# A change to a kernel

A Trainium2 kernel in raw Bass. Each change is traced through the code before it is run; then its result is given, and at the end why.

## The inputs

From the reference program:

~~~python
D_MODEL = 1024
BATCH = 1
SEQ = 512
DEPTH = 2
N_MIXERS = 2
QK_DIM = 64
V_DIM = 2 * QK_DIM
N_HEADS = D_MODEL // V_DIM
ROPE_DIM = QK_DIM // 4
ROPE_THETA = 500000.0
Q_BLOCK = 128
POOL_WINDOWS = (2, 4, 8, 16)
N_POOL_GROUPS = len(POOL_WINDOWS)
POOL_GROUP = D_MODEL // N_POOL_GROUPS
D_FF = 4 * D_MODEL
EPS = 1e-6
LAMBDA_STD = 0.1
kernel_name = "hybrid_diffattn_multiscale_pool_encoder"
_drawn_inputs = setup_inputs
def setup_inputs(seed: int = 0) -> dict:
    key = jax.random.key(seed)
    ks = jax.random.split(key, 20)
    n_attn = (DEPTH + N_MIXERS - 1) // N_MIXERS
    n_pool = DEPTH // N_MIXERS
    f32 = jnp.float32
    nrm = lambda k, shape, s: jax.random.normal(k, shape, f32) * s
    x = jax.random.normal(ks[0], (BATCH, SEQ, D_MODEL), f32)
    offsets = jax.random.randint(ks[1], (BATCH, 1), 0, 4096, dtype=jnp.int32)
    positions = (offsets + jnp.arange(SEQ, dtype=jnp.int32)[None, :]).astype(jnp.int32)
    return {
        "x": x,
        "positions": positions,
        "norm_mix": 1.0 + nrm(ks[2], (DEPTH, D_MODEL), 0.05),
        "norm_mlp": 1.0 + nrm(ks[3], (DEPTH, D_MODEL), 0.05),
        "attn_w_qkv": nrm(ks[4], (n_attn, D_MODEL, 3 * D_MODEL), D_MODEL ** -0.5),
        "attn_w_o": nrm(ks[5], (n_attn, N_HEADS * V_DIM, D_MODEL), (N_HEADS * V_DIM) ** -0.5),
        "attn_q_gain": 1.0 + nrm(ks[6], (n_attn, QK_DIM), 0.05),
        "attn_k_gain": 1.0 + nrm(ks[7], (n_attn, QK_DIM), 0.05),
        "attn_lam_q1": nrm(ks[8], (n_attn, QK_DIM), LAMBDA_STD),
        "attn_lam_k1": nrm(ks[9], (n_attn, QK_DIM), LAMBDA_STD),
        "attn_lam_q2": nrm(ks[10], (n_attn, QK_DIM), LAMBDA_STD),
        "attn_lam_k2": nrm(ks[11], (n_attn, QK_DIM), LAMBDA_STD),
        "attn_sub_gain": 1.0 + nrm(ks[12], (n_attn, V_DIM), 0.05),
        "pool_w": nrm(ks[13], (n_pool, N_POOL_GROUPS, POOL_GROUP, POOL_GROUP), POOL_GROUP ** -0.5),
        "pool_scale": 0.5 + nrm(ks[14], (n_pool, D_MODEL), 0.05),
        "mlp_w1": nrm(ks[15], (DEPTH, D_MODEL, D_FF), D_MODEL ** -0.5),
        "mlp_w2": nrm(ks[16], (DEPTH, D_FF, D_MODEL), D_FF ** -0.5),
    }
def setup_inputs(seed=0):
    import zlib
    import numpy as np
    out = dict(_drawn_inputs(seed))
    spreads = {}
    factors = {'attn_lam_k1': 8.0, 'attn_lam_q2': 8.0}
    for name, (base, spread) in spreads.items():
        noise = np.random.default_rng([zlib.crc32(name.encode()), seed]).standard_normal(out[name].shape)
        drawn = base * np.exp(spread * noise) if base else spread * noise
        out[name] = __import__('jax').numpy.asarray(drawn.astype(out[name].dtype))
    for name, factor in factors.items():
        out[name] = (out[name] * factor).astype(out[name].dtype)
    return out
~~~

## The kernel

This version passes the check below. Parts that the changes do not touch are left out, as marked.

~~~python
import math
from contextlib import ExitStack
import numpy as np
import concourse.bass as bass
from concourse import mybir
F32 = mybir.dt.float32
F32R = mybir.dt.float32r
I32 = mybir.dt.int32
ALU = mybir.AluOpType
ACT = mybir.ActivationFunctionType
AX = mybir.AxisListType
P = 128
D = 1024
S = 512
DFF = 4096
QK = 64
VD = 128
NH = D // VD
# ... lines 19 to 27 left out
BANK = 512
SLAB = 8 * BANK
PIECE = SLAB // 4
FB = 512
NB = DFF // FB
CH = FB // P
# ... lines 34 to 52 left out
def filler_steps():
    at = {(u // 2, u % 2): u * 11 // 16 for u in range(2 * F_V)}
    at |= {(F_V + u // 2, u % 2): 11 + u * 7 // 8 for u in range(2 * (F_Y - F_V))}
    for f in range(F_Y, F_END):
        at |= {(f, u): step for u, (step, _) in enumerate(W_O_PARTS[f - F_Y])}
# ... lines 58 to 76 left out
SIDE_NO = {(what, n): k for k, (_, what, n) in enumerate(SIDE)}
# ... lines 78 to 87 left out
NP = len(PRODUCTS)
P1, P7, P6, P5, P2, P3, P4 = range(NP)
PRODUCT_BANK = (4, 6, 0, 2, 4, 6, 2)
BANK_FREED = {P2: P1, P3: P7, P4: P5}
# ... lines 92 to 96 left out
PLAIN_HOME = {B11: 0, B12: 1, B21: 2, B22: 3}
PIECES = (B11, B12, B21, B22)
PIECE_FREED = {B11: P1, B12: P7, B21: P2, B22: P3}
# ... lines 100 to 102 left out
UNITS = ((0, 0), (1, 0), (2, 0), (3, 0), (2, 1), (3, 1), (0, 1), (1, 1))
NU = len(UNITS)
SUM_HOME = {(0, 0): P2, (1, 0): P4, (1, 1): P1, (0, 1): P3}
# ... lines 106 to 114 left out
def y_at(b):
    return before_block(b, 2 * NP, NU)
def w2_at(b):
    return before_block(b, NP, len(PLAIN_ORDER))
def u_at(b):
    return before_block(b, len(U_ORDER), CH)
# ... lines 121 to 124 left out
def build_trunk(nc, x, positions, norm_mix, norm_mlp, w_qkv, w_o, q_gain, k_gain, lam_q1, lam_k1,
                lam_q2, lam_k2, sub_gain, pool_w, pool_scale, w1, w2, out):
    ctx = ExitStack()
    with ctx:
# ... lines 129 to 167 left out
        u_raw, u_hi, s_raw, s_hi, a11_lo = inside(
            qk_region, ("u_raw", [P, CH, S], F32), ("u_hi", [P, CH, S], F32R), ("s_raw", [P, 4, 2, HALF_T], F32),
            ("s_hi", [P, 3, 2, HALF_T], F32R), ("a11_lo", [P, 2, HALF_T], F32R))
        u_lo, _, s_lo = inside(qk_region, ("u_lo", [P, CH, S], F32R), ("u_hi_again", [P, CH, S], F32R),
# ... lines 172 to 175 left out
        (val0,) = inside(v_region, ("val0", [P, 2, NT, BANK], F32R))
        (x_nat,) = inside(v_region, ("x_nat", [P, NT, D], F32))
        acc = inside(v_region, *[(f"acc{i}", [P, 2, BANK], F32) for i in range(NP)])
        late = v_region + NP * 4 * 1024
        t_shape = [P, 2, BANK]
# ... lines 181 to 189 left out
        b_hi = inside(w_at[1], *[(f"b_hi{k}", t_shape, F32R) for k in range(4)])
        w2_raw = dict(zip(PIECES, lb)) | {T3: lb[1], T1: lt1, T2: lt2, T4: lt4}
        w2_lo = dict(zip(PIECES, lb_lo)) | {T3: lb_lo[1], T1: lt1_lo, T2: lt2_lo, T4: lt4_lo}
        early, later = slice(0, HALF_T), slice(HALF_T, S)
        u_part = {A11: u_raw[:, 0:2, early], "A21": u_raw[:, 0:2, later], A12: u_raw[:, 2:4, early],
                  A22: u_raw[:, 2:4, later]} | {n: s_raw[:, k, :, :] for k, n in enumerate(S_ORDER)}
        u_part_hi = {A11: u_hi[:, 0:2, early], S3: u_hi[:, 0:2, later], A12: u_hi[:, 2:4, early],
                     A22: u_hi[:, 2:4, later], S1: s_hi[:, 0, :, :], S2: s_hi[:, 1, :, :], S4: s_hi[:, 2, :, :]}
        u_part_lo = {A11: a11_lo[:], A12: u_lo[:, 2:4, early], A22: u_lo[:, 2:4, later]}
        u_part_lo |= {n: s_lo[:, k, :, :] for k, n in enumerate(S_ORDER)}
# ... lines 200 to 214 left out
        (val1,) = inside(x_region, ("val1", [P, 2, NT, BANK], F32R))
# ... lines 216 to 248 left out
        pair = [ctx.enter_context(nc.psum_tensor(f"pair{k}", [P, 2, BANK], F32)) for k in range(2)]
        bank = [pair[k // 2][:, k % 2, :] for k in range(4)]
        bank += [ctx.enter_context(nc.psum_tensor(f"bank{k}", [P, BANK], F32)) for k in range(4, 8)]
# ... lines 252 to 263 left out
        stored = [sem(f"stored{k}") for k in range(4)]
# ... lines 265 to 309 left out
        y_ready = sem("y_ready")
        y_added = sem("y_added")
# ... lines 312 to 322 left out
        xo_added = sem("xo_added")
# ... lines 324 to 355 left out
        def sum_part(unit):
            t, nh = unit
            return acc[SUM_HOME[t // 2, nh]][:, t % 2, :]
# ... lines 359 to 362 left out
        def reach(t):
            b0, b1 = max(t * P - PAD, 0), min(t * P + P + PAD, S)
            c0 = b0 - (t * P - PAD)
            return b0, b1, slice(c0, c0 + b1 - b0)
        def turn_dst(what, n):
# ... lines 368 to 371 left out
            return qkT_hi[n % 2][:, "qk".index(what), :], qkT_lo[n % 2][:, "qk".index(what), :]
# ... lines 373 to 380 left out
        def piece(slab, k):
            if slab < WO0:
                n0 = PROJ[slab][0] * D + PROJ[slab][1] * BANK
                return w_qkv.rearrange("(c p) n -> p c n", p=P)[:, 2 * k:2 * k + 2, n0:n0 + BANK]
# ... lines 385 to 391 left out
        def w2_piece(b, n):
            layer, j = divmod(b, NB)
            f0 = j * FB + (int(n[1]) - 1) * 2 * P
            n0 = (int(n[2]) - 1) * BANK
            return w2[layer][f0:f0 + 2 * P, n0:n0 + BANK].rearrange("(k p) n -> p k n", p=P)
        block = ctx.enter_context(nc.Block())
        @block.sync
        def _(sp):
            xv = x.rearrange("a (t p) d -> p (a t) d", p=P)
            for t in range(NT):
                sp.dma_start(x_nat[:, t, :], xv[:, t, :]).then_inc(x_loaded[t], 16)
                sp.dma_start(raw[t][:].rearrange("p (a b) -> p a b", a=2), piece(0, t)).then_inc(raw_loaded[t], 16)
            def load(slab, k, src, width=PIECE):
                sp.wait_ge(w_lo_done, slab * 4 + (k - 3))
                dst = raw[k][:, 0:width]
                if len(src.shape) == 3:
                    dst = dst.rearrange("p (a b) -> p a b", a=src.shape[1])
                sp.dma_start(dst, src).then_inc(raw_loaded[k], 16)
            for s in range(1, MLP0):
                for k in range(4):
                    load(s, k, piece(s, k))
            def load_w1(b, ks):
                for k in ks:
                    load(w1_slab(b), k, w1_piece(b, k))
            def load_pool(ks):
                for k in ks:
                    load(POOLS, k, piece(POOLS, k), 2 * GW)
            def load_w2(b):
                for n in (B11, B12, B22, B21) if b == 0 else PIECES:
                    if b == 0:
                        sp.wait_ge(wo_ready, 2 * NC)
                    elif first(b):
                        sp.wait_ge(y_ready, y_at(b))
                    else:
                        sp.wait_ge(y_ready, y_at(b - 1) + 2 * PIECE_FREED[n] + 2)
                    sp.dma_start(w2_raw[n][:], w2_piece(b, n)).then_inc(w2_loaded[n], 16)
            load_w1(0, range(4))
            load_w1(1, range(4))
            load_w2(0)
            for b in range(2 * NB - 1):
                if b == NB - 2:
                    load_pool((0, 1))
                    load_w2(b + 1)
                    load_pool((2, 3))
                    load_w1(NB, (0, 1))
                    load_w1(NB, (2, 3))
                    load_w1(NB + 1, (0, 1))
                    load_w2(NB)
# ... lines 440 to 455 stand in the diff
            links = [0]
            def link(ins):
                links[0] += 1
                ins.then_inc(pool_chain, 1)
                pool.wait_ge(pool_chain, links[0])
            g.memset(minus_half[:], -0.5).then_inc(consts, 1)
            g.memset(ones[:], 1.0).then_inc(consts, 1)
            link(g.memset(ident[:], 0.0))
            g.affine_select(out=ident[:], in_=ident[:], compare_op=ALU.not_equal, fill=1.0, base=0,
                            pattern=[[-1, P]], channel_multiplier=1).then_inc(consts, 1)
            pool.wait_ge(pos_loaded, 16)
            g.tensor_copy(pos_rows[0:NT, :], posi[0:NT, :]).then_inc(pos_rows_ready, 1)
            pool.wait_ge(consts, 1)
            for i in range(HALF):
                freq = g.memset(inv_freq[:, i:i + 1], float(np.float32(THETA ** (-2.0 * i / ROPE))))
            link(freq)
            T = [ropet[:, n, :] for n in range(16)]
            ang, whole, rem, low, turns_, part, cnt = T[4], T[5], T[6], T[7], T[8], T[9], T[10]
            MAGIC = 1.5 * 2.0 ** 23
            TWO_PI = 2.0 * math.pi
            LIMIT = 3.1415925
            def round_to(dst, src, scale=1.0):
                link(g.tensor_scalar(dst, src, scale, MAGIC, ALU.mult, ALU.add))
                link(g.tensor_scalar(dst, dst, -MAGIC, None, ALU.add))
            def split12(c):
                m, e = math.frexp(c)
                a = math.ldexp(round(m * 2 ** 12), e - 12)
                return a, float(np.float32(c - a))
            def axpy(dst, c, a, b, scaled=T[12]):
                link(g.tensor_scalar(scaled, a, c, None, ALU.mult))
                link(g.tensor_tensor(dst, scaled, b, ALU.add))
            def angle_digits():
# ... lines 488 to 495 left out
            def fraction(dst, count, unit):
                frac = unit / TWO_PI
# ... lines 498 to 502 left out
            def angle_turns():
                link(g.tensor_tensor(turns_, turns_, T[11], ALU.add))
# ... lines 505 to 510 left out
            def angle_reduced():
# ... lines 512 to 515 left out
                for n, shift in enumerate((0.0, math.pi / 2)):
                    link(g.tensor_scalar(T[n], low, shift, None, ALU.add))
# ... lines 518 to 520 left out
            def rope_tables():
                pool.wait_ge(rope_act, 1)
                pool.wait_ge(rope_loaded, 16 * 2)
                for n in range(2):
                    for table, src in ((rope_s[n], T[2]), (rope_c[n], T[3])):
                        sv = src.rearrange("p (t i) -> p t i", i=HALF)
# ... lines 527 to 541 left out
            def qk_root(n):
# ... lines 543 to 546 left out
                if n >= 2 * NT:
                    link(root)
                    half, which, t = n // 8, n // 4 % 2, n % 4
                    r = qk_r[:, n % 2, :].rearrange("p (h m) -> p h m", m=2).unsqueeze(3).to_broadcast([P, 4, 2, QK])
                    dst = qkn[:, 4 * half:4 * half + 4, which, t, :].rearrange("p h (m d) -> p h m d", m=2)
# ... lines 552 to 578 left out
            def norm_sums(m):
                for c in range(SUMMED[m]):
# ... lines 581 to 588 left out
                    g.tensor_tensor(nsum[:], first_sum, nsq[:, c % 4, :], ALU.add).then_inc(n_summed, 1)
# ... lines 590 to 592 left out
            def w2_sum(b, n):
                if n == T1:
                    pool.wait_ge(w2_loaded[B11], 16 * (b + 1))
                    pool.wait_ge(w2_loaded[B12], 16 * (b + 1))
                    if not first(b):
                        pool.wait_ge(y_ready, y_at(b - 1) + 2 * P3 + 2)
                    one, two = B12, B11
                elif n == T3:
# ... lines 601 to 603 left out
                elif n == T2:
                    one, two = B22, T1
                else:
                    pool.wait_ge(w2_loaded[B21], 16 * (b + 1))
                    pool.wait_ge(t_done, t_at(b) + 3)
                    if not first(b):
                        pool.wait_ge(y_ready, y_at(b - 1) + 2 * P4 + 2)
                    one, two = T2, B21
                g.tensor_tensor(w2_raw[n][:], w2_raw[one][:], w2_raw[two][:], ALU.subtract).then_inc(t_done, 1)
            def band(gi):
# ... lines 614 to 631 left out
                for t in (0, 1, NT - 1):
                    b0, b1, cols = reach(t)
                    part_f, part_hi = band_f[:, band_tile(t), cols], band_hi[:, gi, band_tile(t), cols]
                    link(g.tensor_tensor(part_f, part_f, inv_cnt[:, b0:b1], ALU.mult))
                    link(g.tensor_copy(part_hi, part_f))
                    if t in (0, NT - 1):
                        link(g.tensor_tensor(band_lo[:, gi, t // (NT - 1), cols], part_f, f32(part_hi), ALU.subtract))
# ... lines 639 to 662 left out
        def _(act):
# ... lines 664 to 666 left out
            def split_hi(s, k, slot):
# ... lines 668 to 672 left out
                for c in range(2):
                    cols = slice(c * BANK, (c + 1) * BANK)
                    last = a.activation(w_hi[slot][:, k * PIECE + c * BANK:k * PIECE + (c + 1) * BANK], raw[k][:, cols],
                                        ACT.Copy, scale=in_col[:, 2 * k + c:2 * k + c + 1])
                last.then_inc(w_hi_done, 1)
            def w1_hi(b, k):
# ... lines 679 to 681 left out
                else:
                    act.wait_ge(h1_ready, CH * b)
                a.activation(w_hi[0][:, k * PIECE:(k + 1) * PIECE], raw[k][:], ACT.Copy).then_inc(w_hi_done, 1)
            def pool_w_hi(k):
                act.wait_ge(raw_loaded[k], POOLS * 16 + 16)
                act.wait_ge(y_ready, y_at(NB - 1))
                a.activation(pw_hi[:, k, :], raw[k][:, 0:2 * GW], ACT.Copy).then_inc(w_hi_done, 1)
            def w2_hi(b, n):
                if n in PIECES:
                    act.wait_ge(w2_loaded[n], 16 * (b + 1))
                else:
                    act.wait_ge(t_done, t_at(b) + T_ORDER.index(n) + 1)
                if plain(b):
                    home = PLAIN_HOME[n]
                    act.wait_ge(y_ready, y_at(b - 1) + 2 * (P2, P3, P4, P5)[home] + 2)
                else:
                    home = HI_HOME[n]
                    if n in (B21, B22, T4):
                        act.wait_ge(y_ready, y_at(b) + 2 * (P1, P7, P6)[home] + 2)
                    elif not first(b):
                        act.wait_ge(y_ready, y_at(b - 1) + 2 * (P2, P3, P4, P5)[home] + 2)
                a.activation(b_hi[home][:], w2_raw[n][:], ACT.Copy).then_inc(w2_hi_done, 1)
            def h_hi(n):
                t, half = n // 2, n % 2
                act.wait_ge(x_in_turned, n + 1)
                a.activation(hT_hi[:, 4 * half:4 * half + 4, t * P:(t + 1) * P],
                             bank[4 + n % 4][:].rearrange("p (c t) -> p c t", c=4), ACT.Copy)\
                    .then_inc(h_hi_done, 1)
            for t in range(NT):
# ... lines 711 to 718 left out
                if t == 1:
                    for n, gain in enumerate((q_gain, k_gain)):
# ... lines 721 to 726 left out
            def qk_copy(n, src, tile):
# ... lines 728 to 732 left out
                a.activation(qs[n % 4][:], src[:], ACT.Copy, scale=in_r[:, n % NT:n % NT + 1]).then_inc(qk_copied, 1)
            def v_hi_part(half, t, src, tile):
                act.wait_ge(proj_done, tile + 1)
                if half:
                    act.wait_ge(qk_ready, 4 * NT)
                a.activation(val[half][:, 0, t, :], src[:], ACT.Copy, scale=in_r[:, t:t + 1]).then_inc(v_hi_done, 1)
# ... lines 739 to 798 left out
            for i in range(LAST + 1):
# ... lines 800 to 812 left out
                for f in range(F_Y):
                    if TAKE[f] == i and f < F_V:
                        qk_copy(2 * NT + f, bank[6 + f % 2], NT * AHEAD + f)
                    elif TAKE[f] == i:
# ... lines 817 to 830 left out
            def norm_square(m, c):
# ... lines 832 to 834 left out
                elif m:
# ... lines 836 to 842 left out
            def square(b, f):
                act.wait_ge(z_done, b * CH + f + 1)
                a.activation(u_raw[:, f, :], u_raw[:, f, :], ACT.Square).then_inc(u_done, 1)
            def part_hi(b, n):
                if n in S_ORDER:
                    act.wait_ge(s_done, s_at(b) + S_ORDER.index(n) + 1)
                else:
                    act.wait_ge(u_done, CH * b + (2 if n == A11 else CH))
# ... lines 851 to 899 left out
            def plain_up(b):
# ... lines 901 to 907 left out
                for f in range(CH):
                    square(b, f)
                    act.wait_ge(u_done, b * CH + f + 1)
                    a.activation(u_hi[:, f, :], u_raw[:, f, :], ACT.Copy).then_inc(u_hi_done, 1)
# ... lines 912 to 949 left out
        def _(dve):
# ... lines 951 to 957 left out
            def h_lo(n):
                t, half = n // 2, n % 2
                dve.wait_ge(h_hi_done, n + 1)
                dst = slice(4 * half, 4 * half + 4), slice(t * P, (t + 1) * P)
                v.tensor_tensor(hT_lo[:, dst[0], dst[1]], bank[4 + n % 4][:].rearrange("p (c t) -> p c t", c=4),
                                f32(hT_hi[:, dst[0], dst[1]]), ALU.subtract).then_inc(h_lo_done, 1)
            def split_lo(s, k, slot):
                dve.wait_ge(w_hi_done, s * 4 + (k + 1))
                if s >= WO0:
                    cols = slice(k * PIECE, (k + 1) * PIECE)
                    v.tensor_tensor(w_lo[slot][:, cols], raw[k][:], f32(w_hi[slot][:, cols]), ALU.subtract)\
                        .then_inc(w_lo_done, 1)
                    return
                for c in range(2):
                    cols = slice(k * PIECE + c * BANK, k * PIECE + (c + 1) * BANK)
                    last = v.scalar_tensor_tensor(w_lo[slot][:, cols], raw[k][:, c * BANK:(c + 1) * BANK],
                                                  in_col[:, 2 * k + c:2 * k + c + 1], f32(w_hi[slot][:, cols]),
                                                  ALU.mult, ALU.subtract)
                last.then_inc(w_lo_done, 1)
            def w1_lo(b, k):
                split_lo(w1_slab(b), k, 0)
# ... lines 979 to 982 left out
            def w2_low(b, n):
                if plain(b):
                    home, order = PLAIN_HOME[n], PLAIN_ORDER
# ... lines 986 to 989 left out
                dve.wait_ge(w2_hi_done, w2_at(b) + order.index(n) + 1)
                v.tensor_tensor(w2_lo[n][:], w2_raw[n][:], f32(b_hi[home][:]), ALU.subtract).then_inc(w2_lo_done, 1)
# ... lines 992 to 994 left out
            def input_squares(t):
                dve.wait_ge(x_loaded[t], 16)
                v.tensor_tensor_reduce(out=x_sq[:, t, :], in0=x_nat[:, t, :], in1=x_nat[:, t, :], scale=1.0, scalar=0.0,
                                       op0=ALU.mult, op1=ALU.add, accum_out=in_ss[:, t:t + 1]).then_inc(sq_done, 1)
# ... lines 999 to 1015 left out
            v.tensor_scalar(in_v[:], in_ss[:], 1.0 / D, EPS, ALU.mult, ALU.add).then_inc(v_done, 1)
            def finish_columns():
                dve.wait_ge(lam_act, 1)
                link(v.tensor_tensor(neg_lam[:], lam_e[:, 1:2], lam_e[:, 0:1], ALU.subtract))
                link(v.tensor_scalar(neg_lam[:], neg_lam[:], -LAMBDA_INIT, None, ALU.add))
# ... lines 1021 to 1024 left out
            def qk_sum(n):
# ... lines 1026 to 1028 left out
                link(v.tensor_reduce(qk_ss[:, n % 2, :], qsq[n % 2][:].rearrange("p (g d) -> p g d", d=QK), AX.X, ALU.add))
                v.tensor_scalar(qk_v[:, n % 2, :], qk_ss[:, n % 2, :], 1.0 / QK, EPS, ALU.mult, ALU.add)\
                    .then_inc(qk_v_done, 1)
            def qk_norm(n):
                half, which, t = n // 8, n // 4 % 2, n % 4
# ... lines 1034 to 1038 left out
                dst = qkn[:, 4 * half:4 * half + 4, which, t, :].rearrange("p h (m d) -> p h m d", m=2)
# ... lines 1040 to 1047 left out
                last = v.tensor_tensor(dst[:, :, :, HALF:ROPE], rc[:, :, :, HALF:ROPE], rs[:, :, :, 0:HALF], ALU.add)
                last.then_inc(qk_ready, 1)
            def v_lo_part(half, t, src):
                dve.wait_ge(v_hi_done, NT * half + t + 1)
                v.scalar_tensor_tensor(val[half][:, 1, t, :], src[:], in_r[:, t:t + 1], f32(val[half][:, 0, t, :]),
                                       ALU.mult, ALU.subtract)\
                    .then_inc(v_lo_done, 1)
            def turn_lo(what, n):
                hi, lo = turn_dst(what, n)
                src = turn_bank(what, n)[:]
                if what == "map":
                    dve.wait_ge(turn_kept, n + 1)
                    v.tensor_tensor(lo, src, f32(hi), ALU.subtract).then_inc(turn_lo_done, 1)
                    return
                dve.wait_ge(side_kept, SIDE_NO[what, n] + 1)
                v.scalar_tensor_tensor(lo, src, turn_scale(what), f32(hi), ALU.mult, ALU.subtract)\
# ... lines 1064 to 1067 left out
            lam_sum = [v.tensor_tensor_reduce(out=lam_t[:, n, :], in0=lam_in[:, 2 * n, :],
                                              in1=lam_in[:, 2 * n + 1, :], scale=1.0, scalar=0.0,
                                              op0=ALU.mult, op1=ALU.add,
# ... lines 1071 to 1098 left out
            def o_keep(n):
# ... lines 1100 to 1103 left out
                v.tensor_reduce(oc[:, h % 2, 2 * pair * VD:(2 * pair + 2) * VD].rearrange("p (t d) -> p t d", t=2),
                                bank[5][:].rearrange("p (t m d) -> p t d m", t=2, m=2), AX.X, ALU.add)\
# ... lines 1106 to 1113 left out
            def combine(i):
                q = i % 2
                dve.wait_ge(mix_known, i + 1)
                v.scalar_tensor_tensor(probs[q][:, 0, :], probs[q][:, 1, :], mixc[:, q, :], probs[q][:, 0, :],
                                       ALU.mult, ALU.add).then_inc(a_done, 1)
            for i in range(LAST + 1):
# ... lines 1120 to 1136 left out
                if i >= 7 and (i - 7) % NT == 0:
# ... lines 1138 to 1141 left out
                    link(v.tensor_reduce(o_ss[:], osq[:].rearrange("p (t d) -> p t d", t=NT), AX.X, ALU.add))
                    if h:
                        dve.wait_ge(o_normed, h)
                    v.scalar_tensor_tensor(o_v[:], o_ss[:], 1.0 / VD, o_sq[:], ALU.mult, ALU.add).then_inc(o_v_done, 1)
# ... lines 1146 to 1154 left out
            def add_wo(c):
                dve.wait_ge(wo_ready, NC + c + 1)
                dve.wait_ge(y_kept, c + 1)
                v.tensor_tensor(xT[:, c, :], y_part[:, c, :], bank[c][:], ALU.add).then_inc(wo_added, 1)
# ... lines 1159 to 1168 left out
            def norm_v(m):
                dve.wait_ge(n_stat, NT * (m + 1))
                v.tensor_scalar(st_v[:, 0:NT], bank[(7 + 4 * ((m + 1) // 2)) % 8][:, 0:NT], 1.0 / D, EPS, ALU.mult, ALU.add)\
                    .then_inc(n_v, 1)
            def hidden(b, f):
                dve.wait_ge(h1_ready, b * CH + f + 1)
                v.scalar_tensor_tensor(u_raw[:, f, :], up_bank(b, f)[:], 0.0, r_bc[:], ALU.max, ALU.mult)\
                    .then_inc(z_done, 1)
            def part_sum(b, n):
                done = s_at(b) + S_ORDER.index(n)
                if n == S3:
                    dve.wait_ge(u_done, CH * b + 2)
                    one, two, op = A11, "A21", ALU.subtract
                elif n == S1:
                    dve.wait_ge(u_done, CH * b + CH)
                    one, two, op = "A21", A22, ALU.add
                elif n == S2:
# ... lines 1186 to 1191 left out
            def part_lo(b, n):
                dve.wait_ge(u_hi_done, u_at(b) + U_ORDER.index(n) + 1)
# ... lines 1194 to 1196 left out
            def gather(b, idx, tt):
                done = 2 * idx + tt + 1
                dve.wait_ge(y_ready, y_at(b) + done)
                src = bank[(PRODUCT_BANK[idx] + tt + 4 * (b // NB)) % 8][:]
                dst = acc[idx][:, tt, :]
                if first(b):
                    last = v.tensor_copy(dst, src)
                else:
                    dve.wait_ge(y_added, y_at(b - 1) + done)
                    last = v.tensor_tensor(dst, dst, src, ALU.add)
                last.then_inc(y_added, 1)
            def up_phase(b):
                if first(b):
                    norm_v(2 * (b // NB))
                    w2_low(b, B11)
                    if b:
                        w2_low(b, T3)
                        w2_low(b, T2)
                        w1_lo(b + 1, 0)
                    dve.wait_ge(n_rbc, b // NB + 1)
                    hidden(b, 0)
                else:
                    w1_lo(b, 2)
                    w1_lo(b, 3)
# ... lines 1221 to 1223 left out
                    w1_lo(b + 1, 0)
                    w2_low(b, T2)
                    hidden(b, 0)
                    w1_lo(b + 1, 1)
                hidden(b, 1)
                if b == NB:
                    w1_lo(b + 1, 1)
                part_sum(b, S3)
                part_lo(b, A11)
                if b == 0:
                    w2_low(b, T3)
                hidden(b, 2)
                part_lo(b, S3)
                hidden(b, 3)
                if b == 0:
                    w2_low(b, T2)
            def down_phase(b):
                part_sum(b, S1)
                part_sum(b, S2)
                part_sum(b, S4)
                part_lo(b, S2)
                if first(b):
                    w2_low(b, T1)
                gather(b, P1, 0)
                part_lo(b, S1)
                gather(b, P1, 1)
                w2_low(b, B21)
                part_lo(b, A12)
                gather(b, P7, 0)
                part_lo(b, S4)
                gather(b, P7, 1)
                w2_low(b, B22)
                gather(b, P6, 0)
                part_lo(b, A22)
                gather(b, P6, 1)
                w2_low(b, T4)
# ... lines 1260 to 1267 stand in the diff
                dve.wait_ge(y_added, y_at(b))
                link(combine_sums(P2, P1, P2))
                yield
                link(combine_sums(P6, P1, P6))
                link(combine_sums(P7, P6, P7))
                yield
                link(combine_sums(P4, P7, P4, ALU.subtract))
                yield
                link(combine_sums(P1, P7, P5))
                yield
                link(combine_sums(P3, P3, P5))
                link(combine_sums(P3, P3, P6))
                yield
            def plain_hidden(b):
                def hidden_lo(f):
                    dve.wait_ge(u_hi_done, u_at(b) + f + 1)
                    v.tensor_tensor(u_lo[:, f, :], u_raw[:, f, :], f32(u_hi[:, f, :]), ALU.subtract)\
                        .then_inc(u_lo_done, 1)
                hidden(b, 0)
                hidden(b, 1)
                hidden_lo(0)
                hidden(b, 2)
                hidden_lo(1)
                hidden(b, 3)
                hidden_lo(2)
                hidden_lo(3)
            def finish_unit(b, n):
                dve.wait_ge(y_ready, y_at(b) + n + 1)
                if b >= NB:
                    dve.wait_ge(xo_added, n + 1)
                dst = sum_part(UNITS[n])
                v.tensor_tensor(dst, dst, bank[(4 + n % 4 + 4 * (b // NB)) % 8][:], ALU.add).then_inc(y_added, 1)
            def add_turned(c):
                dve.wait_ge(xt_turned, c + 1)
                v.tensor_tensor(xT[:, c, :], xT[:, c, :], bank[c % 4][:], ALU.add).then_inc(xt_added, 1)
            def add_old(n):
                dve.wait_ge(xo_turned, n + 1)
                dst = sum_part(UNITS[n])
                v.tensor_tensor(dst, dst, bank[4 + n % 4][:], ALU.add).then_inc(xo_added, 1)
# ... lines 1307 to 1310 left out
            w1_lo(b, 2)
            w1_lo(b, 3)
# ... lines 1313 to 1316 left out
            w1_lo(NB, 0)
            quarters = sums(b)
            next(quarters)
            w1_lo(NB, 1)
# ... lines 1321 to 1323 left out
            finish_unit(b, 0)
            next(quarters)
            finish_unit(b, 1)
            next(quarters)
            finish_unit(b, 2)
            w1_lo(NB, 2)
            finish_unit(b, 3)
            w1_lo(NB, 3)
            finish_unit(b, 4)
# ... lines 1333 to 1336 left out
            finish_unit(b, 5)
            norm_lo(1, 3)
            finish_unit(b, 6)
            finish_unit(b, 7)
            for c in range(4, NC):
                add_turned(c)
            def rest_of_sum():
                for k, c in enumerate((6, 7)):
# ... lines 1345 to 1347 left out
                    v.tensor_tensor(nsq[:, 1, :], nsq[:, 1, :], nsq[:, c % 4, :], ALU.add).then_inc(pool_rest, 1)
                dve.wait_ge(n_summed, ADDED[2])
                dve.wait_ge(pool_rest, 2)
                v.tensor_tensor(nsum[:], nsum[:], nsq[:, 1, :], ALU.add).then_inc(pool_total, 1)
# ... lines 1352 to 1363 left out
            def pool_add(c):
                dve.wait_ge(pooled, c + 1)
                v.scalar_tensor_tensor(xT[:, c, :], bank[(c + 4) % 8][:], gcol[:, 3, c:c + 1], xT[:, c, :],
                                       ALU.mult, ALU.add).then_inc(pool_added, 1)
            norm_v(1)
            norm_lo(1, 6)
            norm_lo(1, 7)
            dve.wait_ge(n_r, 2)
            pool_lo(0)
            pool_lo(1)
            pool_add(0)
            pool_add(1)
            pool_lo(2)
            norm_lo(2, 0)
            pool_add(2)
            norm_lo(2, 1)
            pool_lo(3)
            for c in range(3, NC):
                pool_add(c)
                norm_lo(2, c - 1)
            norm_lo(2, NC - 1)
            for b in range(NB, 2 * NB - 1):
                up_phase(b)
                down_phase(b)
            b = 2 * NB - 1
            w1_lo(b, 2)
            w1_lo(b, 3)
            for n in PLAIN_ORDER:
                w2_low(b, n)
            for _ in sums(b):
                pass
            plain_hidden(b)
            for n in range(3):
                add_old(n)
            finish_unit(b, 0)
            finish_unit(b, 1)
# ... lines 1400 to 1406 stand in the diff
                return nc.tensor.matmul(o, lhsT, rhs, start=start, stop=stop, **kw)
            def three(o, lh, ll, rh, rl_, start, stop):
                mm(o, lh, rh, start=start)
                mm(o, lh, rl_)
                return mm(o, ll, rh, stop=stop)
            pe.wait_ge(consts, 3)
            def turn_in(t):
                pe.wait_ge(x_loaded[t], 16)
                for half in range(2):
                    n = 2 * t + half
                    if n >= 4:
                        pe.wait_ge(h_lo_done, max(H_AT[k] for k in range(n - 3)) + 1)
                    for c in range(4):
                        last = nc.tensor.transpose(bank[4 + n % 4][:, c * P:(c + 1) * P],
                                                   x_nat[:, t, (4 * half + c) * P:(4 * half + c + 1) * P], ident[:])
                    last.then_inc(x_in_turned, 1)
            def project(tile, dst, pieces=range(4)):
                s, t = divmod(tile, NT)
                hi, lo = w_hi[s % 2], w_lo[s % 2]
                for c in range(2 * pieces[0], 2 * pieces[-1] + 2):
                    if t == 0 and c % 2 == 0:
                        pe.wait_ge(w_lo_done, 4 * s + c // 2 + 1)
                    if s == 0 and c % 4 == 0:
                        pe.wait_ge(h_lo_done, H_AT[2 * t + c // 4] + 1)
                    cols = slice(t * P, (t + 1) * P)
                    last = three(dst[:], hT_hi[:, c, cols], hT_lo[:, c, cols],
                                 hi[:, c * BANK:(c + 1) * BANK], lo[:, c * BANK:(c + 1) * BANK],
                                 c == 0, c == NC - 1)
                if pieces[-1] == 3:
                    last.then_inc(proj_done, 1)
            def turn(what, n):
                if what == "map":
                    pe.wait_ge(a_done, n + 1)
                    src = [probs[n % 2][:, 0, t * P:(t + 1) * P] for t in range(NT)]
                elif what == "o":
                    pe.wait_ge(o_normed, n + 1)
                    src = [oc[:, n % 2, t * P:(t + 1) * P] for t in range(NT)]
                else:
                    which = "qk".index(what)
                    pe.wait_ge(qk_ready, 2 * NT * (n // (NH // 2)) + NT * which + NT)
                    src = [qkn[:, n, which, t, :] for t in range(NT)]
# ... lines 1448 to 1455 left out
                for t in range(NT):
                    last = nc.tensor.transpose(turn_bank(what, n)[:, t * P:(t + 1) * P], src[t], ident[:])
# ... lines 1458 to 1471 left out
            for c in range(2):
                mm(bank[0][:], hT_hi[:, c, 0:P], w_hi[0][:, c * BANK:(c + 1) * BANK], start=c == 0)
                mm(bank[0][:], hT_lo[:, c, 0:P], w_hi[0][:, c * BANK:(c + 1) * BANK])
            pe.wait_ge(w_lo_done, 1)
            for c in range(2):
                mm(bank[0][:], hT_hi[:, c, 0:P], w_lo[0][:, c * BANK:(c + 1) * BANK])
# ... lines 1478 to 1490 left out
            def scores(i):
# ... lines 1492 to 1497 left out
                cols = slice(t * P, (t + 1) * P)
                for n, (lhs, rhs) in enumerate(((hi, hi), (hi, lo), (lo, hi))):
                    for m in range(2):
                        rows = slice(m * QK, (m + 1) * QK)
                        last = mm(bank[m][:], lhs[rows, 0, cols], rhs[rows, 1, :], start=n == 0, stop=n == 2)
                last.then_inc(scored, 1)
            def values(i):
                h, t = divmod(i, NT)
                half = h // (NH // 2)
                pe.wait_ge(turn_lo_done, i + 1)
                if t == 0:
                    pe.wait_ge(v_lo_done, NT * (half + 1))
                if t % 2 == 0 and i:
                    pe.wait_ge(o_kept, i // 2)
                cols = slice(h % 4 * VD, (h % 4 + 1) * VD)
                main = t % 2 * 2 * VD
                for k in range(NT):
                    keys = slice(k * P, (k + 1) * P)
                    mm(bank[5][:, main:main + 2 * VD], aT_hi[:, i % 2, keys], val[half][:, :, k, cols],
                       start=k == 0, skip_group_check=True)
                    last = mm(bank[5][:, main:main + VD], aT_lo[:, i % 2, keys], val[half][:, 0, k, cols],
                              stop=k == NT - 1, skip_group_check=True)
                last.then_inc(pv_done, 1)
            def filler(f, part):
                dst = bank[6 + f % 2]
                if part == 0:
# ... lines 1524 to 1526 left out
                    elif F_V <= g < F_Y:
                        pe.wait_ge(v_lo_done, NT + g - F_V + 1)
                    elif g >= F_Y:
# ... lines 1530 to 1545 left out
            def w_o_part(dst, c, k, start, stop):
                slot = (WO0 + k // 4) % 2
                cols = slice(k % 4 * D + c * P, k % 4 * D + (c + 1) * P)
                return three(dst[:], w_hi[slot][:, cols], w_lo[slot][:, cols], oT[k][:, 0, :], oT[k][:, 1, :],
# ... lines 1550 to 1591 left out
            def up_part(b, f, c):
                cols = slice(c * FB + f * P, c * FB + (f + 1) * P)
                return three(up_bank(b, f)[:], w_hi[0][:, cols], w_lo[0][:, cols], hT_hi[:, c, :], hT_lo[:, c, :],
# ... lines 1595 to 1603 left out
            def up(b):
                for k in range(2):
                    pe.wait_ge(w_lo_done, 4 * w1_slab(b) + k + 1)
                    for f in range(CH):
                        if k == 0:
                            idx, tt = ((P6, 0), (P6, 1), (P4, 0), (P4, 1))[f]
                            pe.wait_ge(y_added, y_at(b - 1) + 2 * idx + tt + 1)
# ... lines 1611 to 1613 left out
                for f in range(CH):
                    up_last(b, f)
            def first_tiles(b, cs):
                m = 2 * (b // NB)
                for c in cs:
# ... lines 1619 to 1621 left out
                    for f in range(min(c + 1, CH)):
                        for c2 in range(c + 1) if f == c else (c,):
                            last = up_part(b, f, c2)
                            if f == CH - 1 and c2 % 2:
                                last.then_inc(up_piece, 1)
                            if f == c == CH - 1 and c2 == 2:
                                for t in range(NT):
                                    stat(m, t)
            def first_last(b):
                for f in range(CH):
                    up_last(b, f)
                    if f == b // NB:
                        spread(b // NB)
            def products(b):
                for idx, (left, right) in enumerate(PRODUCTS):
                    hi, lo = u_part_hi[left], u_part_lo[left]
                    for tt in range(2):
                        if tt == 0:
                            order = W2_LO_FIRST if first(b) else W2_LO_ORDER
                            pe.wait_ge(w2_lo_done, w2_at(b) + order.index(right) + 1)
                            pe.wait_ge(u_lo_done, u_at(b) + U_ORDER.index(left) + 1)
                        if idx in BANK_FREED:
                            pe.wait_ge(y_added, y_at(b) + 2 * BANK_FREED[idx] + tt + 1)
                        dst = bank[(PRODUCT_BANK[idx] + tt + 4 * (b // NB)) % 8]
                        cols = slice(tt * P, (tt + 1) * P)
                        for k in range(2):
                            last = three(dst[:], hi[:, k, cols], lo[:, k, cols], b_hi[HI_HOME[right]][:, k, :],
                                         w2_lo[right][:, k, :], k == 0, k == 1)
                        last.then_inc(y_ready, 1)
            def unit(b, n, ks=range(CH)):
                t, nh = UNITS[n]
                dst = bank[(4 + n % 4 + 4 * (b // NB)) % 8]
                if n >= 4 and ks[0] == 0:
                    pe.wait_ge(y_added, y_at(b) + n - 3)
                cols = slice(t * P, (t + 1) * P)
                for k in ks:
                    piece_of = f"B{k // 2 + 1}{nh + 1}"
                    if n == 0:
                        pe.wait_ge(u_lo_done, u_at(b) + k + 1)
                    if n in (0, 4):
                        pe.wait_ge(w2_lo_done, w2_at(b) + PLAIN_ORDER.index(piece_of) + 1)
                    last = three(dst[:], u_hi[:, k, cols], u_lo[:, k, cols], b_hi[PLAIN_HOME[piece_of]][:, k % 2, :],
# ... lines 1664 to 1669 stand in the diff
                unit(b, 0, (3,))
                unit(b, 1, (3,))
            pe.wait_ge(o_kept, 2 * NH)
            w_o_rest((5,), (4, 5, 6))
            w_o_rest(range(4), (7,))
            pe.wait_ge(side_lo_done, len(SIDE))
            w_o_rest((4,), (4, 5, 6, 7))
            w_o_rest((5, 6, 7), (7,))
            def stat(m, t):
                if t == 0:
                    if m == 1:
                        pe.wait_ge(pool_total, 1)
                    else:
                        pe.wait_ge(n_squared, NC * (m + 1))
                        pe.wait_ge(n_summed, ADDED[m + 1])
                dst, cols = bank[(7 + 4 * ((m + 1) // 2)) % 8][:, t:t + 1], slice(t * P, (t + 1) * P)
                last = mm(dst, nsum[:, cols], ones[:, 0:1], start=True, stop=m < 2)
                for c in range(SUMMED[2], NC) if m == 2 else ():
                    last = mm(dst, nsq[:, c % 4, cols], ones[:, 0:1], stop=c == NC - 1)
                last.then_inc(n_stat, 1)
            def spread(n):
                pe.wait_ge(n_diag, NT * (n + 1))
                mm(bank[(6 + 4 * n) % 8][:], ones[:], diag[:], start=True, stop=True).then_inc(n_spread, 1)
            def turn_unit(n):
                t, nh = UNITS[n]
                pe.wait_ge(y_added, y_at(NB - 1) + n + 1)
                src = sum_part((t, nh))
                for cc in range(4):
                    if n == 4:
                        pe.wait_ge(xt_added, cc + 1)
                    last = nc.tensor.transpose(bank[cc][:, t * P:(t + 1) * P], src[:, cc * P:(cc + 1) * P], ident[:])
                    if n in (3, NU - 1):
                        last.then_inc(xt_turned, 1)
            def turn_old(n):
                t, nh = UNITS[n]
                if n < 4:
                    pe.wait_ge(z_done, CH * (2 * NB - 1) + n + 1)
                else:
                    pe.wait_ge(xo_added, n - 3)
                for cc in range(4):
                    last = nc.tensor.transpose(bank[4 + n % 4][:, cc * P:(cc + 1) * P],
                                               xT[:, 4 * nh + cc, t * P:(t + 1) * P], ident[:])
# ... lines 1712 to 1716 left out
            def pool_map(gi, ts=range(NT)):
                for t in ts:
                    for c in range(2):
# ... lines 1720 to 1723 left out
                        cols = slice(t * P, (t + 1) * P)
                        wc = slice(c * GW, (c + 1) * GW)
                        last = three(bank[(2 * gi + t // 2 + 4) % 8][:, t % 2 * GW:(t % 2 + 1) * GW],
                                     hT_hi[:, 2 * gi + c, cols], hT_lo[:, 2 * gi + c, cols],
# ... lines 1728 to 1730 left out
            def windows(c):
                gi = c // 2
                dst = bank[(c + 4) % 8]
                for t in range(NT):
                    b0, b1, cols = reach(t)
                    zc = slice(c % 2 * P, (c % 2 + 1) * P)
                    mm(dst[:, b0:b1], zn_hi[:, gi % 2, t, zc], band_hi[:, gi, band_tile(t), cols], start=t == 0,
                       skip_group_check=True)
                    if t in (0, NT - 1):
                        mm(dst[:, b0:b1], zn_hi[:, gi % 2, t, zc], band_lo[:, gi, t // (NT - 1), cols],
                           skip_group_check=True)
                    last = mm(dst[:, b0:b1], zn_lo[:, gi % 2, t, zc], band_hi[:, gi, band_tile(t), cols],
# ... lines 1743 to 1753 left out
            unit(b, 2)
            turn_unit(0)
            turn_unit(1)
            unit(b, 3)
            turn_unit(2)
            unit(b, 4)
            turn_unit(3)
            unit(b, 5)
            unit(b, 6)
            turn_unit(4)
            turn_unit(5)
            unit(b, 7)
            turn_unit(6)
            pool_map(0, (0, 1))
            turn_unit(7)
            pool_map(0, (2, 3))
            pool_map(1)
            keep_warm(8)
            for t in range(NT):
                stat(1, t)
            pool_map(2)
            pe.wait_ge(n_v, 2)
            pool_map(3)
            pe.wait_ge(band_ready, NG)
            for gi in range(NG):
                if gi == 3:
                    first_tiles(NB, range(2))
                pe.wait_ge(zn_lo_done, NT * (gi + 1))
                windows(2 * gi)
                windows(2 * gi + 1)
            first_tiles(NB, (2, 3))
            first_last(NB)
            products(NB)
            for b in range(NB + 1, 2 * NB - 1):
                up(b)
                products(b)
            b = 2 * NB - 1
            up(b)
            for n in range(3):
                turn_old(n)
            first_units(b)
# ... lines 1795 to 1801 stand in the diff
_ONE_LAYER = {"attn_w_qkv", "attn_w_o", "attn_q_gain", "attn_k_gain", "attn_lam_q1", "attn_lam_k1",
              "attn_lam_q2", "attn_lam_k2", "attn_sub_gain", "pool_w", "pool_scale"}
def kernel(**inputs):
    import concourse.bacc as bacc
    from concourse.bass_utils import run_bass_kernel_spmd
    nc = bacc.Bacc("TRN2", target_bir_lowering=False, num_devices=1, dynamic_dma_scratch_size=1024)
    arrays, args = {}, []
    for name in _INS:
        a = np.ascontiguousarray(inputs[name])
        arrays[f"in_{name}"] = a
        ap = nc.dram_tensor(f"in_{name}", a.shape, mybir.dt.from_np(a.dtype), kind="ExternalInput").ap()
        args.append(ap[0] if name in _ONE_LAYER else ap)
    args.append(nc.dram_tensor("out", (1, S, D), F32, kind="ExternalOutput").ap())
    build_trunk(nc, *args)
    r = run_bass_kernel_spmd(nc, [arrays], core_ids=[0])
    return r.results[0]["out"]
~~~

## The check

Each version is built for the chip and then run in the instruction-level simulator with its race detector on. The run must end, and the outputs must be finite and agree with the reference within bounds. A version can fail by a data race, a semaphore race, a deadlock, NaN or inf, wrong values, a read of memory that it has not written, or a refusal by the build. The simulator fills memory that was never written with NaN and refuses most reads of bytes that still belong to an earlier tile.

## Change 1, to the kernel above

~~~diff
--- before.py
+++ after.py
@@ -440,16 +440,25 @@
                     load_w1(NB + 1, (2, 3))
                 elif b == 2 * NB - 2:
                     load_w2(b + 1)
+                elif b == 0:
+                    load_w2(1)
+                    load_w1(2, range(4))
                 elif b != NB - 1:
                     load_w1(b + 2, (0, 1))
                     load_w2(b + 1)
                     load_w1(b + 2, (2, 3))
             ov = out.rearrange("a (t p) d -> p (a t) d", p=P)
-            for n, (t, nh) in enumerate(UNITS):
+            for n, (t, nh) in enumerate(UNITS[:-1]):
                 sp.wait_ge(y_added, y_at(2 * NB - 1) + n + 1)
                 sp.dma_start(ov[:, t, nh * BANK:(nh + 1) * BANK], sum_part((t, nh))).then_inc(stored[n % 4], 16)
+            t, nh = UNITS[-1]
+            for k in range(2):
+                sp.wait_ge(y_added, y_at(2 * NB - 1) + NU + k)
+                half = slice(k * BANK // 2, (k + 1) * BANK // 2)
+                sp.dma_start(ov[:, t, nh * BANK + half.start:nh * BANK + half.stop], sum_part((t, nh))[:, half])\
+                    .then_inc(stored[3], 16)
             for k in range(4):
-                sp.wait_ge(stored[k], 16 * (NU // 4))
+                sp.wait_ge(stored[k], 16 * (2 if k < 3 else 3))
         @block.gpsimd
         def _(pool):
             g = nc.gpsimd
@@ -1260,8 +1269,8 @@
                 for idx in (P5, P2, P3, P4):
                     gather(b, idx, 0)
                     gather(b, idx, 1)
-                    if b == 0 and idx in (P5, P2):
-                        w1_lo(b + 1, (P5, P2).index(idx))
+                    if b == 0 and idx in (P5, P4):
+                        w1_lo(b + 1, (P5, P4).index(idx))
             def sums(b):
                 def combine_sums(dst, one, two, op=ALU.add):
                     return v.tensor_tensor(acc[dst][:], acc[one][:], acc[two][:], op)
@@ -1400,7 +1409,12 @@
             for n in range(3, NU):
                 add_old(n)
                 finish_unit(b, n - 1)
-            finish_unit(b, NU - 1)
+            for k, half in enumerate((slice(0, BANK // 2), slice(BANK // 2, BANK))):
+                dve.wait_ge(y_ready, y_at(b) + NU + k)
+                dve.wait_ge(xo_added, NU)
+                dst = sum_part(UNITS[NU - 1])[:, half]
+                src = bank[(4 + (NU - 1 - 3 * k) % 4 + 4 * (b // NB)) % 8]
+                v.tensor_tensor(dst, dst, src[:, half], ALU.add).then_inc(y_added, 1)
         @block.tensor
         def _(pe):
             def mm(o, lhsT, rhs, start=False, stop=False, **kw):
@@ -1664,6 +1678,19 @@
                                  w2_lo[piece_of][:, k % 2, :], k == 0, k == CH - 1)
                 if ks[-1] == CH - 1:
                     last.then_inc(y_ready, 1)
+            def last_unit(b):
+                n = NU - 1
+                t, nh = UNITS[n]
+                cols = slice(t * P, (t + 1) * P)
+                for unit_of, half in ((n, slice(0, BANK // 2)), (n - 3, slice(BANK // 2, BANK))):
+                    dst = bank[(4 + unit_of % 4 + 4 * (b // NB)) % 8]
+                    pe.wait_ge(y_added, y_at(b) + (n - 3 if unit_of == n else unit_of + 1))
+                    for k in range(CH):
+                        piece_of = f"B{k // 2 + 1}{nh + 1}"
+                        last = three(dst[:, half], u_hi[:, k, cols], u_lo[:, k, cols],
+                                     b_hi[PLAIN_HOME[piece_of]][:, k % 2, half], w2_lo[piece_of][:, k % 2, half],
+                                     k == 0, k == CH - 1)
+                    last.then_inc(y_ready, 1)
             def first_units(b):
                 unit(b, 0, range(3))
                 unit(b, 1, range(3))
@@ -1795,7 +1822,7 @@
             for n in range(3, NU):
                 turn_old(n)
                 unit(b, n - 1)
-            unit(b, NU - 1)
+            last_unit(b)
 _INS = ["x", "positions", "norm_mix", "norm_mlp", "attn_w_qkv", "attn_w_o", "attn_q_gain", "attn_k_gain",
         "attn_lam_q1", "attn_lam_k1", "attn_lam_q2", "attn_lam_k2", "attn_sub_gain", "pool_w", "pool_scale",
         "mlp_w1", "mlp_w2"]
~~~

### Trace

1. The diff, hunk by hunk.
- Hunk 1, sync: at b == 0 the order becomes `load_w2(1)` then `load_w1(2, range(4))`. The last store splits into two 256-column halves on `stored[3]`, and the final counts change. Touches `raw[k]`, `w2_raw`, `w_lo_done`, `y_ready`, `y_added`, `stored`.
- Hunk 2, vector `down_phase`: for b == 0, `w1_lo(1, 1)` moves from after the P2 gathers to after the P4 gathers. Touches `w_lo[0]`, `raw[1]`, `w_hi_done`, `w_lo_done`.
- Hunk 3, vector: `finish_unit(b, 7)` becomes two half adds, with new `y_ready` and `xo_added` waits and a chosen bank.
- Hunk 4, tensor: new `last_unit`, two accumulation groups of 256 columns, two `y_ready` increments.
- Hunk 5, tensor: `unit(b, NU - 1)` becomes `last_unit(b)`.

2. Constants. NB = 4096/512 = 8, CH = 4, NU = 8, NP = 7, so P1=0, P7=1, P6=2, P5=3, P2=4, P3=5, P4=6. The last block is b = 15, and Y stands for `y_at(15)`. The unit bank is `(4 + n % 4 + 4) % 8` = n % 4. `turn_old` uses `bank[4 + n % 4]`, which is disjoint from banks 0 to 3. UNITS[7] = (1, 1), so t = 1 and nh = 1.

3. `last_unit`, first half. unit_of = 7, bank 3, columns 0:256. The wait is `y_added >= Y + 4`. `finish_unit(15, n)` increments in order, so Y+4 means `finish_unit(15, 3)` has completed its read of bank 3. This equals the old `y_at(b) + n - 3`. Bank 3 is free when the group starts.

4. Second half. unit_of = 4, bank 0, columns 256:512, wait `y_added >= Y + 5`. Bank 0 was last written by unit 4 and read by `finish_unit(15, 4)`, whose increment gives Y+5. Does unit 4 hold the bank later than that? Units 5 and 6 use banks 1 and 2, so nothing else touches bank 0 afterwards. The write is ordered after the last read.

5. Accumulation bits. Each half opens with `start = (k == 0)` on the first `mm` of `three`. The Trainium skill, page "PSUM — Partial Sum Buffer", states that such a matmul clears the written-bits of its whole bank on the quadrants written. The two groups sit in banks 3 and 0, so neither clears the other, and the earlier groups in those banks are finished and read. Each group writes 12 matmuls into the same 256 columns, the first overwriting. Shapes: lhsT [128, 128], rhs `[:, k % 2, half]` [128, 256] of a [P, 2, BANK] tile, output [128, 256] fp32 at byte 0 or 1024 of a 2 KiB bank. Offsets are element-aligned and N is below 512.

6. Waits of `unit` that `last_unit` drops. `u_lo_done` is waited only at n == 0 and `w2_lo_done` only at n in (0, 4). For n = 7 the old call made neither wait. The pieces are B12 (k = 0, 1) and B22 (k = 2, 3), waited by unit 4, whose nh is also 1. The tensor queue passed those waits earlier, so the operands are written.

7. `y_ready` counts. Units 0 to 6 give Y+1 to Y+7, half 0 gives Y+8, half 1 gives Y+9. All come from matmuls, which the Trainium skill, page "TensorE: Matmul & The Clock Gate", states start and end in program order. Each value therefore has one meaning. Block 15 is the last, so no later `y_at` shifts.

8. Vector halves. k = 0: waits `y_ready >= Y + 8`, src bank `(4 + 7 % 4 + 4) % 8` = 3, columns 0:256. k = 1: waits Y+9, `(7 - 3) % 4` = 0, bank 0, columns 256:512. Both match steps 3 and 4. Can the vector read of bank 3 collide with the tensor write of half 1? That write goes to bank 0, and bank 0 is read only after Y+9. `finish_unit(15, 6)` reads bank 2 meanwhile, a third bank. `dst` is `acc[P1][:, 1, half]`, last written by `add_old(7)`; `xo_added >= 8` orders that write, as `n + 1` did before. The two adds touch disjoint columns. Each has one PSUM input and one SBUF input, starting at partition 0.

9. Is there a cycle at the tail? The vector loop runs `add_old(n)`, `finish_unit(n - 1)`. Y+5 comes from `finish_unit(15, 4)`, which needs `add_old(5)` before it and `y_ready >= Y + 5`. `turn_old(5)` and unit 4 precede `last_unit` on the tensor queue. Every wait points backwards.

10. Stores. n = 0 to 6 wait Y+1 to Y+7 and use `stored[n % 4]`: stored[0] gets n = 0, 4; stored[1] 1, 5; stored[2] 2, 6; stored[3] gets n = 3 only, plus two halves. Totals 32, 32, 32, 48 match `16 * (2 if k < 3 else 3)`. Half k waits `y_added >= Y + 8 + k`, which the k-th half add supplies. Three DMAs share `stored[3]`; could a partial count pass? The only wait is on the full 48, which needs all three. Destinations are columns 512:768 and 768:1024 of tile 1, disjoint, together covering the old range.

11. Hunk 1, order at b == 0. Old: w1(2) pieces 0, 1, w2(1), pieces 2, 3. Write s for `w1_slab(2)`. `load(s, k)` waits `w_lo_done >= 4s + k - 3`, the split of piece k of block 1. So piece 1 now waits for the moved `w1_lo(1, 1)`, after the P4 gathers. `load_w2(1)` waits `y_ready >= y_at(0) + 2 * PIECE_FREED[n] + 2`, that is +2, +4, +10, +12, all from `products(0)`. Do those products need a load now queued behind? They need `w2_lo_done` and `u_lo_done` of block 0 and gathers P1, P7, P5, none depending on slab s. `load_w1(1, ...)` was issued before the loop. Each load keeps its own wait and semaphore, so the reorder opens no overwrite.

12. Hunk 2, counter order. `w_lo_done` increments stay `w1_lo(1, 0)`, `w1_lo(1, 1)`, then `w1_lo(1, 2)`, `w1_lo(1, 3)` at the head of `up_phase(1)`. No other split lies between the P2 and P4 gathers, so count values keep their meaning. The move is later, so the wait `w_hi_done >= 4 * w1_slab(1) + 2` and the overwrite of `w_lo[0]` lose no ordering.

13. Does anything before the P4 gathers need `w1_lo(1, 1)`? The P3 and P4 gathers wait on `y_ready` from `products(0)`. `up(1)` waits for that split but follows `products(0)`. On the scalar queue `w2_hi(0, n)` for B21, B22, T4 is needed by `products(0)`; `w1_hi(1, k)` reads `raw[k]`, loaded earlier. A cycle would need `w1_hi(2, 1)` ahead of block 0's copies. The scalar engine's ordering lines are left out. The printed vector order consumes that split only in `up_phase(1)`, after `w1_lo(1, 2)` and `w1_lo(1, 3)`.

14. Do later users of slab s meet a cycle? Pieces 0 and 1 are now behind `load_w2(1)`, which ends with product P3 of block 0, and piece 1 also behind the moved `w1_lo(1, 1)`, after the P4 gathers. Their consumers `w1_lo(2, 0)` and `w1_lo(2, 1)` run in `up_phase(1)`, later than that. Pieces 2 and 3 wait for `w1_lo(1, 2)` and `w1_lo(1, 3)` as before. The w2 loads of block 1 only come earlier relative to the w1 loads.

15. Weighing. No printed line yields a race, a miscount or a cycle. The riskiest new access is the tensor write of half 1 into bank 0, closed by `pe.wait_ge(y_added, y_at(b) + (... unit_of + 1))` at Y+5, with the read closed by `y_ready >= Y + 9`. The remaining risk is a deadlock through the unprinted scalar order in step 13. The version is expected to pass.

Verdict before the run: it passes the check (chance of passing: 88 in 100).

### Result

The version passed the check. It also gave the right result on a Trainium2 chip.

## Why change 1 passed

A near version failed with a data race:

~~~text
PsumBankConflict: PSUM bank conflict (core 0): DVE READ(pair1) and the earlier PE WRITE(pair1) both use PSUM bank 3, partitions 0-31, and nothing orders them: the earlier instruction is PE instruction #4682 and engine DVE is only synchronized with PE instructions through #4670.
Prior Instruction I-10986 :  PE Matmult out=[dt.float32@pair1_set+768:[[1024, 128], [1, 256]]] in=[dt.float32r@s_b_hi3_118_set+768:[[1024, 128], [1, 256]], dt.float32r@s_u_lo_77_set+1664:[[2048, 128], [1, 128]]] start_tensor_calc=False stop_tensor_calc=True tile_size=(128, 128) tile_position=(0, 0)  update:S[y_ready]++1
[cut]
~~~

From that version to this one:

~~~diff
--- before.py
+++ after.py
@@ -1414,5 +1414,6 @@
                 dve.wait_ge(xo_added, NU)
                 dst = sum_part(UNITS[NU - 1])[:, half]
-                v.tensor_tensor(dst, dst, bank[(4 + (NU - 1) % 4 + 4 * (b // NB)) % 8][:, half], ALU.add).then_inc(y_added, 1)
+                src = bank[(4 + (NU - 1 - 3 * k) % 4 + 4 * (b // NB)) % 8]
+                v.tensor_tensor(dst, dst, src[:, half], ALU.add).then_inc(y_added, 1)
         @block.tensor
         def _(pe):
@@ -1681,8 +1682,8 @@
                 n = NU - 1
                 t, nh = UNITS[n]
-                dst = bank[(4 + n % 4 + 4 * (b // NB)) % 8]
-                pe.wait_ge(y_added, y_at(b) + n - 3)
                 cols = slice(t * P, (t + 1) * P)
-                for half in (slice(0, BANK // 2), slice(BANK // 2, BANK)):
+                for unit_of, half in ((n, slice(0, BANK // 2)), (n - 3, slice(BANK // 2, BANK))):
+                    dst = bank[(4 + unit_of % 4 + 4 * (b // NB)) % 8]
+                    pe.wait_ge(y_added, y_at(b) + (n - 3 if unit_of == n else unit_of + 1))
                     for k in range(CH):
                         piece_of = f"B{k // 2 + 1}{nh + 1}"
~~~

The riskiest place was the split last unit, where VectorE adds the first half while TensorE still computes the second. The Trainium skill, page "PSUM — Partial Sum Buffer", gives the rule: two engines on one bank and quadrant at once collide even on disjoint columns, raising `PSUM_COLLISION` on trn2 and mostly corrupting the read.

In the near version both halves went to bank 3. The message names the write `pair1_set+768`: 512 + 256, so bank 3, columns 256:512. It carries `stop_tensor_calc=True` and `y_ready++1`, so it is the last matmul of half 1. DVE was synchronized only through #4670, twelve instructions before #4682, matching the 4 × 3 matmuls of that half. The DVE read is not printed. The synchronization point identifies it: twelve matmuls back is the end of half 0, so the read is the first half add, whose only wait on a TensorE semaphore is `y_ready` at `y_at(b) + NU` and which reads columns 0:256.

This version sends half 1 to bank 0 through `unit_of = n - 3`, and VectorE follows with `(NU - 1 - 3 * k) % 4`. Bank 0 is free because `pe.wait_ge(y_added, ... unit_of + 1)` waits for `y_at(15) + 5`, the add of unit 4. The read of bank 0 waits for `y_at(15) + 9`, raised by the last matmul there. Bank 3 is read after +8 and takes no later write.

The trace in hindsight. Steps 4 and 8 decided it: half 1 writes bank 0 after Y+5, so the read of bank 3 meets no TensorE write.

Step 8 is false in one place: "`dst` is `acc[P1][:, 1, half]`". With t = 1 and nh = 1, `SUM_HOME[t // 2, nh]` is `SUM_HOME[0, 1]` = P3, so `dst` is `acc[P3][:, 1, half]`. The ordering holds, since `add_old(7)` writes the same `sum_part` and `xo_added >= 8` covers it.

Step 11 rested on the left-out `w1_slab`, and step 13 on the left-out scalar order. The run ended, which settles the deadlock doubt of step 13.

To carry over. When one matmul output is split into column halves so that VectorE reads the first half early, check that the half still being written lies in another PSUM bank, because disjoint columns of one bank still collide. Check also that a wait on the borrowed bank's last reader precedes the new write.
